# A change to a kernel

A Trainium2 kernel in raw Bass. Each change is traced through the code before it is run; then its result is given, and at the end why.

## The inputs

From the reference program:

~~~python
D_MODEL = 1024
BATCH = 1
SEQ = 1024
DEPTH = 1
DEC_BATCH = 1
DEC_SEQ = 512
PAST_LEN = 128
HEAD_DIM = 64
NA_HEADS = 8
WG_HEADS = 8
WG_KV_HEADS = 2
WG_GROUP = WG_HEADS // WG_KV_HEADS
NA_WIDTH = NA_HEADS * HEAD_DIM
WG_WIDTH = WG_HEADS * HEAD_DIM
WG_KV_WIDTH = WG_KV_HEADS * HEAD_DIM
MIX_WIDTH = NA_WIDTH + WG_WIDTH
IN_WIDTH = 3 * NA_WIDTH + WG_WIDTH + 2 * WG_KV_WIDTH
D_FF = -(-8 * D_MODEL // (3 * 256)) * 256
GRID_W = 64
NA_WIN_ROWS = 8
NA_WIN_COLS = 16
N_META = 16
WINDOW = 128
BLOCK = 128
T5_BUCKETS = 32
T5_MAX_DIST = 128
EPS = 1e-6
NEG_INF = -1e30
SPLITS = (NA_WIDTH, 2 * NA_WIDTH, 3 * NA_WIDTH, 3 * NA_WIDTH + WG_WIDTH,
          3 * NA_WIDTH + WG_WIDTH + WG_KV_WIDTH)
kernel_name = "hybrid_na_swa_encoder"
_drawn_inputs = setup_inputs
def setup_inputs(seed: int = 0) -> dict:
    key = jax.random.key(seed)
    ks = jax.random.split(key, 20)
    f32 = jnp.float32
    def nrm(k, shape, scale):
        return jax.random.normal(k, shape, f32) * scale
    def gain(k, shape):
        return 1.0 + 0.02 * jax.random.normal(k, shape, f32)
    return {
        "x_prompt": nrm(ks[0], (BATCH, SEQ, D_MODEL), 1.0),
        "x_sample": nrm(ks[1], (DEC_BATCH, DEC_SEQ, D_MODEL), 1.0),
        "meta_tokens": nrm(ks[2], (N_META, D_MODEL), 1.0),
        "t5_table": nrm(ks[3], (T5_BUCKETS, WG_HEADS), 0.1),
        "norm1_g": gain(ks[4], (DEPTH, D_MODEL)),
        "w_in": nrm(ks[5], (DEPTH, D_MODEL, IN_WIDTH), D_MODEL ** -0.5),
        "qn_a_g": gain(ks[6], (DEPTH, HEAD_DIM)),
        "kn_a_g": gain(ks[7], (DEPTH, HEAD_DIM)),
        "rpb_a": nrm(ks[8], (DEPTH, NA_HEADS, 2 * NA_WIN_ROWS - 1, 2 * NA_WIN_COLS - 1), 0.1),
        "qn_b_g": gain(ks[9], (DEPTH, HEAD_DIM)),
        "kn_b_g": gain(ks[10], (DEPTH, HEAD_DIM)),
        "sink_b": nrm(ks[11], (DEPTH, WG_HEADS), 0.5),
        "outn_a_g": gain(ks[12], (DEPTH, NA_WIDTH)),
        "outn_b_g": gain(ks[13], (DEPTH, WG_WIDTH)),
        "w_out": nrm(ks[14], (DEPTH, MIX_WIDTH, D_MODEL), MIX_WIDTH ** -0.5),
        "norm2_g": gain(ks[15], (DEPTH, D_MODEL)),
        "w_gate": nrm(ks[16], (DEPTH, D_MODEL, D_FF), D_MODEL ** -0.5),
        "w_up": nrm(ks[17], (DEPTH, D_MODEL, D_FF), D_MODEL ** -0.5),
        "w_down": nrm(ks[18], (DEPTH, D_FF, D_MODEL), D_FF ** -0.5),
    }
def setup_inputs(seed=0):
    import zlib
    import numpy as np
    out = dict(_drawn_inputs(seed))
    spreads = {}
    factors = {'qn_a_g': 4.822,
     'kn_a_g': 5.285,
     'qn_b_g': 4.968,
     'kn_b_g': 4.933,
     'sink_b': 8.0,
     'outn_a_g': 15.765,
     'outn_b_g': 15.586,
     'norm2_g': 5.117,
     't5_table': 3.443,
     'rpb_a': 3.094}
    for name, (base, spread) in spreads.items():
        noise = np.random.default_rng([zlib.crc32(name.encode()), seed]).standard_normal(out[name].shape)
        drawn = base * np.exp(spread * noise) if base else spread * noise
        out[name] = __import__('jax').numpy.asarray(drawn.astype(out[name].dtype))
    for name, factor in factors.items():
        out[name] = (out[name] * factor).astype(out[name].dtype)
    return out
~~~

## The kernel

This version passes the check below. Parts that the changes do not touch are left out, as marked.

~~~python
from contextlib import ExitStack
import numpy as np
import concourse.bass as bass
from concourse import mybir
F32 = mybir.dt.float32
F32R = mybir.dt.float32r
ALU = mybir.AluOpType
ACT = mybir.ActivationFunctionType
P = 128
D = 1024
KT = D // P
SEG = 512
NSEG = 3
# ... lines 14 to 23 left out
KEYS = MK + WIN
# ... lines 25 to 45 left out
def hybrid_encoder_layer(nc, x_prompt, x_sample, meta_tokens, t5_table, norm1_g, w_in, qn_a_g, kn_a_g,
# ... lines 47 to 57 left out
        return nc.alloc_sbuf_tensor_at(name, list(shape), dtype, offset=BASE + offset)
# ... lines 59 to 69 left out
    ident = r("ident", [P, P])
    head_mean = r("head_mean", [P, P])
    eps = r("eps", [P, 1])
# ... lines 73 to 77 left out
    ssq = r("ssq", [P, 13])
    rms = r("rms", [P, 13])
    group_rms = [r(f"group_rms{i}", [P, 2]) for i in range(2)]
    small = r.offset
    qm = r("qm", [P, NSEG, KT, SEG])
    qm_at = [small + g * KT * SEG * 4 for g in range(NSEG)]
# ... lines 84 to 115 left out
    s2 = Region(qm_at[2])
    qs = {"prompt": [[s2(f"qs_p{i}{j}", [P, 2 * SEG], F32R) for j in "hl"] for i in range(2)]}
    s2 = Region(v_at + 4 * 640 * 4)
    qs["sample"] = [[s2(f"qs_s{i}{j}", [P, SEG], F32R) for j in "hl"] for i in range(2)]
    bias = [s(f"bias{i}", [P, 3, KEYS]) for i in range(2)]
# ... lines 121 to 127 left out
    bdh, bdl = s("bdh", [P, SEG], F32R), s("bdl", [P, SEG], F32R)
# ... lines 129 to 131 left out
    s = Region(qm_at[2] + KT * SEG * 4)
    woh, wol = s("woh", [P, KT, D], F32R), s("wol", [P, KT, D], F32R)
    woraw = [s(f"woraw{i}", [P, D]) for i in range(2)]
# ... lines 135 to 140 stand in the diff
    y_at -= y_at % 32
# ... lines 142 to 154 stand in the diff
    line_a_dram = nc.dram_tensor("line_a_dram", [6, NA, LEN_A], F32, kind="Internal").ap()
    line_b_dram = nc.dram_tensor("line_b_dram", [3, NA, LEN_B], F32, kind="Internal").ap()
    table_a = nc.dram_tensor("table_a", [2, 3, NA, P, WIN], F32, kind="Internal").ap()
    table_b = nc.dram_tensor("table_b", [3, NA, P, KEYS], F32, kind="Internal").ap()
    with ExitStack() as ctx:
        bank = [ctx.enter_context(nc.psum_tensor(f"bank{i}", [P, 512], F32)) for i in range(8)]
        def sem(name):
            return ctx.enter_context(nc.semaphore(name))
# ... lines 163 to 192 left out
        root_done = sem("root_done")
# ... lines 194 to 196 left out
        k_lo = sem("k_lo")
        v_turned = sem("v_turned")
        v_hi = sem("v_hi")
        v_lo = sem("v_lo")
# ... lines 201 to 236 left out
        y_in = sem("y_in")
        ms_hi = sem("ms_hi")
        ms_lo = sem("ms_lo")
        mix_mm = sem("mix_mm")
        mix_add = sem("mix_add")
# ... lines 242 to 253 stand in the diff
        gate_hi = sem("gate_hi")
        gate_lo = sem("gate_lo")
# ... lines 256 to 259 left out
        gate_mm = sem("gate_mm")
# ... lines 261 to 268 left out
        def wait(eng, s, v):
            if not isinstance(v, int) or v > 0:
                eng.wait_ge(s, v)
        def waits_apart(eng, *waits):
            for s, v in waits:
                wait(eng, s, v)
            eng.sem_inc(passed[eng.engine], 1)
        def phase_end(eng, k):
            eng.drain().then_inc(phase_done, 1)
            eng.wait_ge(phase_done, 5 * k)
# ... lines 279 to 281 left out
            return pe.matmul(out, lhs[1], rhs[0], start=False, stop=stop, skip_group_check=True)
        def f32(ap):
# ... lines 284 to 290 stand in the diff
            first = 0 if g == 0 else 5 + 4 * (g - 1)
            src = x_of["sample"] if g == 2 else x_of["prompt"]
            t0 = 0 if g == 2 else g * SEG
            tiles = [(first + i, P, i * P, src[t0 + i * P:t0 + (i + 1) * P, :]) for i in range(4)]
            if g == 0:
                tiles.append((first + 4, META, SEG, meta_tokens[:, :]))
            return tiles
        def pairs(eng, body):
# ... lines 299 to 305 stand in the diff
            if kind == "q":
                return i * P + (0 if slot == 0 else 1536)
            if kind == "kv":
                return i * P + (512 if slot == 0 else 1024)
            return 2048 if slot == 0 else 2176
        def normed_number(g, kind, slot, i):
            return 13 * g + (2 * i + slot if kind == "q" else i + 8 if kind == "kv" else 12)
        def v_number(g, kind, i):
            return 5 * g + (i if kind == "kv" else 4)
        def units(g, kind, slot):
            u = [(0, SEG, bank[slot], bank[4 + slot])]
            if g == 0 and kind != "q":
                u.append((SEG, META, bank[2 + slot], bank[5]))
            return u
        def v_turns(g, kind):
            v = raw[1]
            if kind == "kvb" or g == 2:
                return [(v[:, t * P:(t + 1) * P], P, bank[6], t * P) for t in range(4)]
            return [(v[:, t * 64:(t + 1) * 64], 64, bank[6 + t // 4], (t % 4) * P) for t in range(8)]
# ... lines 325 to 445 left out
        def steps(eng, at_, step):
            def body(p, before):
                for hh in range(2):
                    for t in range(at_.nt):
                        step(p, hh, t, True, hh == 1 or before)
# ... lines 451 to 463 left out
        def mix_tile(i, slot):
            flat = qm[:, :, :, :].rearrange("p g k c -> p g (k c)")
            seg = flat[:, bass.ds(i // 2, 1), :].rearrange("p o (k c) -> p (o k) c", k=KT)
            return seg[:, :, bass.ds((i % 2) * 2 * P + slot * P, P)]
# ... lines 468 to 474 left out
        def _(sp):
            def norm_first(g):
                for m, rows, _, src in norm_tiles(g)[:3]:
                    sp.dma_start(xt[g][m % 3][0:rows, :], src).then_inc(x_in[m % 3], 16)
                sp.dma_start(g1[g][:, :], norm1_g.broadcast_to((P, D))).then_inc(g_in, 16)
# ... lines 480 to 500 left out
            with nc.allow_non_contiguous_dma("bias rows of 31 and per-head gains"):
                norm_first(0)
                first_weights(0)
                sp.dma_start(ident[:, :], c_ident).then_inc(const_in, 16)
# ... lines 505 to 509 left out
                sp.dma_start(sink[:, :], sink_b.broadcast_to((P, NA))).then_inc(const_in, 16)
# ... lines 511 to 549 left out
            def attention_loads(a):
# ... lines 551 to 576 left out
                phase_end(sp, END_OF[f"att{a}"])
            first_weights(1)
            norm_rest(1)
            phase_end(sp, END_OF["norm1"])
            weight_loads(1)
            phase_end(sp, END_OF["proj1"])
# ... lines 583 to 587 left out
            phase_end(sp, END_OF["norm2"])
            weight_loads(2)
            phase_end(sp, END_OF["proj2"])
            for a in (2, 3):
                attention_loads(a)
# ... lines 593 to 603 stand in the diff
                for dst, src, s_in, s_free in ((graw, gate_cols[:, :, bass.ds(f * P, P)], gate_in, gate_lo),
                                               (uraw, up_cols[:, :, bass.ds(f * P, P)], up_in, up_lo)):
                    if not first:
# ... lines 607 to 610 left out
                sp.dma_start(draw[:, :, :].rearrange("p k c -> p (k c)"),
                             w_down[0, bass.ds(f * P, P), :]).then_inc(down_in, 16)
            ffn_loads(0, True)
            with sp.Fori(1, NF) as f:
# ... lines 615 to 621 left out
        def _(pool):
            pool.memset(line_a[:, :], 0.0).then_inc(line_zero, 1)
            def project(g):
                def weight_lo(it):
                    for slot in range(2):
                        pool.wait_ge(w_hi, 18 * g + it * 2 + slot + 1)
                        pool.tensor_tensor(wl[slot][:, :, :], wraw[slot][:, :, :], f32(wh[slot][:, :, :]),
                                           ALU.subtract).then_inc(w_lo, 1)
                def body(it, kind, i):
                    if kind != "kvb":
                        weight_lo(it + 1)
# ... lines 633 to 636 left out
            def attention(a):
# ... lines 638 to 647 left out
                def masks(p, hh):
# ... lines 649 to 653 left out
                    for k in range(3):
                        b_, r_, m_ = (x.rearrange(order, k=3, c=A.cols) for x, order in (
# ... lines 656 to 693 left out
                phase_end(pool, END_OF[f"att{a}"])
# ... lines 695 to 701 left out
            for k in range(1, KT, 2):
                pool.wait_ge(wo_lo, k)
                pool.wait_ge(wo_hi, k + 1)
                pool.tensor_tensor(wol[:, k, :], woraw[k % 2][:, :], f32(woh[:, k, :]), ALU.subtract
                                   ).then_inc(wo_lo, 1)
            with pool.Fori(0, 6) as i:
                for slot in range(2):
                    waits_apart(pool, (ms_hi, i * 2 + slot + 1))
# ... lines 710 to 716 stand in the diff
                    pool.wait_ge(s_hi, f + 1)
                    pool.tensor_tensor(lo[:, :, :], rw[:, :, :], f32(hi[:, :, :]), ALU.subtract).then_inc(s_lo, 1)
            with pool.Fori(0, NF) as f:
                ffn(f, False)
        @blk.scalar
        def _(act):
            def lay_out_a(q):
                R, W = GEO["prompt" if q == 0 else "sample"]
                for c in range(W):
                    src = line_a_dram[3 * q, 0:1, PAD_A + (R - 1) * 3 * W - c:][0]
                    src = bass.AP(src.tensor, src.offset, [[LEN_A, 3 * NA], [-3 * W, R], [1, WIN]])
                    dst = table_a[q].rearrange("k h (r c) j -> (k h) r c j", c=W)[:, :, c, :]
                    act.dma_start(dst, src).then_inc(table_a_out[q], 16)
            def lay_out_b():
                for k0, n, off in ((0, MK, P - 1), (MK, WIN, LEN_BM + P - 1)):
                    src = line_b_dram[0, 0:1, off:][0]
                    src = bass.AP(src.tensor, src.offset, [[LEN_B, 3 * NA], [-1, P], [1, n]])
                    dst = table_b[:, :, :, k0:k0 + n].rearrange("k h p c -> (k h) p c")
                    act.dma_start(dst, src).then_inc(table_b_out, 16)
            def norm(g):
# ... lines 737 to 743 left out
                for k, (m, rows, c0, _) in enumerate(tiles):
                    act.wait_ge(x_in[m % 3], 16 * (m // 3 + 1))
                    act.activation(junk1[0:rows, :], xt[g][m % 3][0:rows, :], ACT.Square,
                                   accum_out=ssq[0:rows, m:m + 1]).then_inc(ss_done, 1)
                    act.wait_ge(ss_done, m + 1)
                    act.activation(rms[0:rows, m:m + 1], ssq[0:rows, m:m + 1], ACT.Sqrt, bias=eps[0:rows, :],
                                   scale=1.0 / D).then_inc(rms_done, 1)
# ... lines 751 to 756 left out
            def weight_hi(g, it, slot, free):
# ... lines 758 to 760 left out
                act.activation(wh[slot][:, :, :], wraw[slot][:, :, :], ACT.Copy).then_inc(w_hi, 1)
            def project(g):
                sq, rt = sq_of[g // 2], rt_of[g // 2]
                def body(it, kind, i):
                    normed_slots = (0, 1) if kind == "q" else (0,)
                    j0 = normed_number(g, kind, 0, i)
                    for slot in range(2):
# ... lines 768 to 772 left out
                        wait(act, normed, j0 - 1 if kind == "q" and slot == 0 and not isinstance(i, int) else j0)
                        if slot in normed_slots:
                            for u0, w, b, _ in us:
                                act.activation(raw[slot][:, u0:u0 + w], b[:, 0:w], ACT.Copy)
# ... lines 777 to 783 stand in the diff
                                src = src.rearrange("p (r t c) -> p t r c", r=8, c=W)
                                dst = dst.rearrange("p (t r c) -> p t r c", r=8, c=W)
                            op = act.activation(dst, src, ACT.Copy)
                            if g == 0:
                                src = us[1][2][:, 0:META].rearrange("p (o c) -> p o c", o=1)
                                op = act.activation(vtm[:, :].rearrange("p (o c) -> p o c", o=8),
                                                    src.broadcast_to((P, 8, META)), ACT.Copy)
                            op.then_inc(v_copied, 1)
# ... lines 792 to 798 stand in the diff
                    if kind != "q":
                        act.wait_ge(v_turned, v_number(g, kind, i) + 1)
                        for src, hi, _ in v_dests(g, kind, i):
                            op = act.activation(hi, src, ACT.Copy)
                        if g == 0:
                            c = 4 * P if kind == "kvb" else i * P
                            op = act.activation(vmh[:, bass.ds(c, P)], bank[5][:, 0:P], ACT.Copy)
                        op.then_inc(v_hi, 1)
                        act.wait_ge(normed, j0 + 1)
                        for x, hi, _, _ in k_parts(g, kind, i):
                            op = act.activation(hi, x, ACT.Copy)
                        op.then_inc(k_hi, 1)
                    if isinstance(it, int) and it == 0 and g < 2:
                        with nc.allow_non_contiguous_dma("runs of bias lines"):
# ... lines 813 to 819 left out
            def attention(a):
# ... lines 821 to 834 left out
                def step(p, hh, t, now, before):
# ... lines 836 to 842 left out
                    if b:
# ... lines 844 to 849 left out
                        wait(act, pv_done, m - b[2] + last_block - ago * nt + 1)
# ... lines 851 to 854 left out
                    if b:
                        m = A.tile(*b)
                        waits_apart(act, (inv_done, m + 1))
                        if b[2] == 0:
                            wait(act, m_turned, A.head(b[0], b[1]) - 1)
# ... lines 860 to 862 left out
                    if t == 2 and before:
# ... lines 864 to 866 left out
                        act.activation(pmh[0:rows, :], bank[2][0:rows, WIN:WIN + P], ACT.Copy).then_inc(m_hi, 1)
# ... lines 868 to 873 left out
                    if now and t == 3:
                        h = A.tile(p, hh, 0)
                        waits_apart(act, (pv_done, h if A.seq == "prompt" else h - nt))
                        act.activation(A.v_stage(hh)[0], A.v_of(p, hh)[0], ACT.Copy).then_inc(v_staged, 1)
# ... lines 878 to 894 left out
            for k in range(KT):
                act.wait_ge(wo_in[k % 2], 16 * (k // 2 + 1))
                act.activation(woraw[k % 2][:, :], woraw[k % 2][:, :], ACT.Copy,
                               scale=out_gain[:, k:k + 1]).then_inc(wo_scaled, 1)
                act.wait_ge(wo_scaled, k + 1)
                act.activation(woh[:, k, :], woraw[k % 2][:, :], ACT.Copy).then_inc(wo_hi, 1)
            def mix_hi(i, slot, first=False):
                if not first:
                    act.wait_ge(mix_mm, (i - 1) * 4 + slot * 2 + 2)
                act.activation(msh[slot][:, :, :], mix_tile(i, slot), ACT.Copy).then_inc(ms_hi, 1)
                if not first or slot:
                    waits_apart(act, (o_sum, i * 2 + slot))
                act.activation(osq[:, :, :], mix_tile(i, slot), ACT.Square).then_inc(o_sq, 1)
                act.wait_ge(o_ss, i * 2 + slot + 1)
                if not first:
                    act.wait_ge(mix_add, (i - 1) * 4 + slot * 2 + 2)
                act.activation(group_rms[slot][:, :], bank[6][:, 0:2], ACT.Sqrt, bias=eps[:, :], scale=2.0 / D
# ... lines 912 to 922 stand in the diff
                mix_hi(1, slot)
                mix_ss(0, slot, slot == 0)
            with act.Fori(2, 6) as i:
# ... lines 926 to 950 stand in the diff
                    act.wait_ge(gate_mm, f * 3 + u + 1)
                    if not first:
                        act.wait_ge(act_lo, (f - 1) * 3 + u + 1)
                    act.activation(act_f[:, u * SEG:(u + 1) * SEG], bank[u][:, :], ACT.Silu
                                   ).then_inc(silu_done, 1)
                if not last:
                    split_hi(graw, gh, gate_in, gate_mm, f * 3 + 3, f + 1, gate_hi)
                split_hi(draw, dh, down_in, down_mm, None if first else f * 24, f, down_hi)
                for u in range(3):
# ... lines 960 to 962 left out
                    act.activation(acth[:, u * SEG:(u + 1) * SEG], act_f[:, u * SEG:(u + 1) * SEG], ACT.Copy
                                   ).then_inc(act_hi, 1)
            ffn(0, True, False)
            with act.Fori(1, NF - 1) as f:
# ... lines 967 to 969 left out
        def _(dve):
            dve.memset(eps[:, :], EPS).then_inc(eps_ready, 1)
# ... lines 972 to 982 left out
            def norm(g):
                tiles = norm_tiles(g)
                dve.wait_ge(g_in, 16 * (g + 1))
                def evac(m, rows, c0):
                    for b in range(2):
# ... lines 988 to 990 left out
                        dve.tensor_tensor(htl[sl], src, f32(hth[sl]), ALU.subtract).then_inc(turned_lo, 1)
                for k, (m, rows, c0, _) in enumerate(tiles):
                    dve.wait_ge(rms_done, m + 1)
                    dve.reciprocal(rms[0:rows, m:m + 1], rms[0:rows, m:m + 1]).then_inc(rinv_done, 1)
                    dve.wait_ge(rinv_done, m + 1)
                    x = xt[g][m % 3][0:rows, :]
                    dve.scalar_tensor_tensor(out=x, in0=x, scalar=rms[0:rows, m:m + 1], in1=g1[g][0:rows, :],
                                             op0=ALU.mult, op1=ALU.mult).then_inc(xn_done, 1)
# ... lines 999 to 1004 left out
            def project(g):
                sq, rt = sq_of[g // 2], rt_of[g // 2]
                def body(it, kind, i):
                    for slot in (0, 1) if kind == "q" else (0,):
                        j = normed_number(g, kind, slot, i)
                        us = units(g, kind, slot)
                        dve.wait_ge(root_done, j + 1)
                        for u0, w, _, _ in us:
                            op = dve.reciprocal(rt[slot][:, u0:u0 + w], rt[slot][:, u0:u0 + w])
                        op.then_inc(recip_done, 1)
                        dve.wait_ge(recip_done, j + 1)
                        for u0, w, _, _ in us:
                            if kind == "q":
                                out = qm[:, g, bass.ds(i + 4 * slot, 1), :].rearrange("p o c -> p (o c)")
                                gain = gains[:, 2 * slot:2 * slot + 1]
                            else:
                                out = rt[slot][:, u0:u0 + w]
                                gain = gains[:, 1:2] if kind == "kv" else gains[:, 3:4]
                            op = dve.scalar_tensor_tensor(out=out, in0=raw[slot][:, u0:u0 + w], scalar=gain,
                                                          in1=rt[slot][:, u0:u0 + w], op0=ALU.mult, op1=ALU.mult)
                        op.then_inc(normed, 1)
                    if kind != "q":
                        dve.wait_ge(v_hi, v_number(g, kind, i) + 1)
                        for src, hi, lo in v_dests(g, kind, i):
                            op = dve.tensor_tensor(lo, src, f32(hi), ALU.subtract)
                        if g == 0:
                            c = 4 * P if kind == "kvb" else i * P
                            op = dve.tensor_tensor(vml[:, bass.ds(c, P)], bank[5][:, 0:P],
                                                   f32(vmh[:, bass.ds(c, P)]), ALU.subtract)
                        op.then_inc(v_lo, 1)
                        dve.wait_ge(k_hi, v_number(g, kind, i) + 1)
                        for x, _, lo, native in k_parts(g, kind, i):
                            op = dve.tensor_tensor(lo, x, f32(native), ALU.subtract)
                        op.then_inc(k_lo, 1)
                pairs(dve, body)
                phase_end(dve, END_OF[f"proj{g}"])
            def attention(a):
# ... lines 1042 to 1053 left out
                def biases(p, hh):
                    if A.group == "B":
# ... lines 1056 to 1058 left out
                        dve.memset(bias[hh][:, :, META + 1:MK], MASKED).then_inc(bias_full, 1)
# ... lines 1060 to 1069 left out
                def step(p, hh, t, now, before):
# ... lines 1071 to 1089 left out
                    if t == 3 and before:
                        rows = META * nt
                        dve.wait_ge(m_hi, A.head(*head_before(p, hh)) + 1)
                        dve.tensor_tensor(pml[0:rows, :], bank[2][0:rows, WIN:WIN + P], f32(pmh[0:rows, :]),
                                          ALU.subtract).then_inc(m_lo, 1)
                    b = back(A, p, hh, t, 3, now, before)
                    if b:
                        dve.wait_ge(p_hi, A.tile(*b) + 1)
                        hi, lo = A.pt_out(b[1], b[2])
                        dve.tensor_tensor(lo, bank[2 + b[2] % 2][:, 0:WIN].rearrange("p (k c) -> p k c", c=P),
                                          f32(hi), ALU.subtract).then_inc(p_lo, 1)
                    if now and hh == 1 and t == 3:
                        double_q(p + 1, 0)
                    if hh == 0 and t == 0 and before:
                        double_q(p, 1)
                steps(dve, A, step)
                phase_end(dve, END_OF[f"att{a}"])
# ... lines 1107 to 1114 left out
                attention(a)
            for k in range(0, KT, 2):
                wait(dve, wo_lo, k)
# ... lines 1118 to 1125 stand in the diff
                                      mybir.AxisListType.X, ALU.add).then_inc(o_sum, 1)
# ... lines 1127 to 1132 stand in the diff
                        yt = yt.rearrange("p o c -> p (o c)")
                        for group in range(2):
                            if group:
                                dve.wait_ge(mix_part, i * 4 + slot * 2 + half + 1)
                            op = dve.scalar_tensor_tensor(
# ... lines 1138 to 1171 stand in the diff
                        dve.wait_ge(down_mm, f * 24 + 2 * t + half + 1)
                        yt = y[:, t, half * 512:half * 512 + 512]
                        dve.tensor_tensor(yt, down_bank(t, half)[:, :], yt, ALU.add).then_inc(y_add, 1)
            def ffn(f, first):
                if not first:
                    add_down(f - 1)
                for u in range(3):
                    dve.wait_ge(up_mm, f * 3 + u + 1)
                    dve.wait_ge(silu_done, f * 3 + u + 1)
                    a_ = act_f[:, u * SEG:(u + 1) * SEG]
                    dve.tensor_tensor(a_, UP_BANKS[u][:, :], a_, ALU.mult).then_inc(act_done, 1)
                for u in range(3):
                    dve.wait_ge(act_hi, f * 3 + u + 1)
                    c = slice(u * SEG, (u + 1) * SEG)
                    dve.tensor_tensor(actl[:, c], act_f[:, c], f32(acth[:, c]), ALU.subtract).then_inc(act_lo, 1)
            ffn(0, True)
            with dve.Fori(1, NF) as f:
# ... lines 1189 to 1191 left out
        def _(pe):
# ... lines 1193 to 1199 left out
            def norm(g):
                for m, rows, _, _ in norm_tiles(g):
                    pe.wait_ge(xn_done, m + 1)
                    for b in range(2):
                        wait(pe, turned_lo, 2 * (m - 2) + b + 1)
                        for k in range(4):
                            c = (4 * b + k) * P
                            op = pe.transpose(bank[2 * (m % 2) + b][:, k * rows:(k + 1) * rows],
                                              xt[g][m % 3][0:rows, c:c + P], ident[0:rows, 0:rows])
# ... lines 1209 to 1211 left out
                phase_end(pe, END_OF[f"norm{g}"])
            def project(g):
                sq, rt = sq_of[g // 2], rt_of[g // 2]
                def products(it, kind, i, slot):
                    pe.wait_ge(w_lo, 18 * g + it * 2 + slot + 1)
                    for u0, w, b, _ in units(g, kind, slot):
                        for k in range(KT):
                            rhs = (hth[:, k, u0:u0 + w], htl[:, k, u0:u0 + w])
                            op = product(pe, b[:, 0:w], (wh[slot][:, k, :], wl[slot][:, k, :]), rhs,
                                         k == 0, k == KT - 1)
                    op.then_inc(mm_done, 1)
                def after(kind, i, slot, first=False):
                    if kind == "q" or slot == 0:
# ... lines 1225 to 1234 stand in the diff
                        op.then_inc(mean_done, 1)
                    else:
                        v = v_number(g, kind, i)
                        waits_apart(pe, (v_copied, v + 1), (v_lo, v))
                        for src, rows, b, c0 in v_turns(g, kind):
                            op = pe.transpose(b[0:rows, c0:c0 + P], src, ident[:, :])
                        if g == 0:
                            pe.wait_ge(root_done, normed_number(g, kind, 0, i) + 1)
                            op = pe.transpose(bank[5][:, 0:P], vtm[:, :], ident[:, :])
                        op.then_inc(v_turned, 1)
                def pair(it, kind, i, before, first=False):
                    products(it, kind, i, 0)
                    if before:
                        after(*before, 1)
# ... lines 1249 to 1251 left out
                with pe.Fori(1, 4) as i:
# ... lines 1253 to 1259 left out
            def attention(a):
# ... lines 1261 to 1263 left out
                def scores(p, hh, t):
# ... lines 1265 to 1268 left out
                    wait(pe, maxed, n - 1)
# ... lines 1270 to 1278 left out
                def step(p, hh, t, now, before):
# ... lines 1280 to 1286 left out
                    if b:
                        m = A.tile(*b)
                        pe.wait_ge(scaled, m + 1)
                        wait(pe, p_lo, m - 1)
# ... lines 1291 to 1304 left out
                    if b:
                        blocks = [x for x in range(nt) if A.tiles_of_block(x)[-1] == b[2]]
                        v = A.v_stage(b[1])
                        for x in blocks:
                            pe.wait_ge(p_lo, A.tile(*b) + 1)
                            if x == 0:
                                pe.wait_ge(v_staged, A.head(b[0], b[1]) + 1)
                                pe.wait_ge(v_staged_lo, A.head(b[0], b[1]) + 1)
                                wait(pe, o_out, A.head(b[0], b[1]) - 1)
# ... lines 1314 to 1317 left out
                    if t == A.add_meta and before:
# ... lines 1319 to 1321 left out
                        for x in range(nt):
                            bd = [y_[0:rows, x * HD:(x + 1) * HD] for y_ in (bdh, bdl)]
                            o = bank[4 + 2 * hp[1] + x // 4][0:HD, (x % 4) * P:(x % 4 + 1) * P]
# ... lines 1325 to 1327 left out
                phase_end(pe, END_OF[f"att{a}"])
# ... lines 1329 to 1332 left out
                attention(a)
            norm(2)
# ... lines 1335 to 1342 stand in the diff
                        if not (first and slot == 0):
                            pe.wait_ge(mix_add, i * 4 + slot * 2 + half - 1)
                        for k in range(KT):
                            if first and slot == 0 and half == 0:
                                pe.wait_ge(wo_lo, k + 1)
                            op = product(pe, bank[2 * half + k // 4][:, :],
                                         (msh[slot][:, k, :], msl[slot][:, k, :]),
                                         (woh[:, k, c], wol[:, k, c]), k % 4 == 0, k % 4 == 3)
                        op.then_inc(mix_mm, 1)
                        if half == 0:
                            pe.wait_ge(o_sum, i * 2 + slot + 1)
                            if not (first and slot == 0):
                                pe.wait_ge(o_root, i * 2 + slot)
                            for group in range(2):
                                op = pe.matmul(bank[6][:, group:group + 1], osum[slot][:, group, :],
# ... lines 1358 to 1382 stand in the diff
                    if not first:
# ... lines 1384 to 1393 stand in the diff
                pe.wait_ge(act_lo, f * 3 + 3)
                for t in range(12):
# ... lines 1396 to 1403 left out
            def ffn(f, first, second):
                gate_or_up(f, first, (gh, gl), bank[0:3], gate_lo, gate_mm, silu_done)
# ... lines 1406 to 1410 left out
            with pe.Fori(2, NF) as f:
                ffn(f, False, False)
            down(NF - 1, False)
def shape_constants():
    ident = np.eye(P, dtype=np.float32)
# ... lines 1416 to 1457 left out
        args.append(nc.dram_tensor(name, a.shape, mybir.dt.from_np(a.dtype), kind="ExternalInput").ap())
# ... lines 1459 to 1463 left out
~~~

## The check

Each version is built for the chip and then run in the instruction-level simulator with its race detector on. The run must end, and the outputs must be finite and agree with the reference within bounds. A version can fail by a data race, a semaphore race, a deadlock, NaN or inf, wrong values, a read of memory that it has not written, or a refusal by the build. The simulator fills memory that was never written with NaN and refuses most reads of bytes that still belong to an earlier tile.

## Change 1, to the kernel above

~~~diff
--- before.py
+++ after.py
@@ -135,6 +135,8 @@
     msh = [s(f"msh{i}", [P, KT, P], F32R) for i in range(2)]
     msl = [s(f"msl{i}", [P, KT, P], F32R) for i in range(2)]
     junk2 = s("junk2", [P, D])
+    xn = [s(f"xn{i}", [P, D]) for i in range(2)]
+    g2 = s("g2", [P, D])
     osq = s("osq", [P, KT, P])
     osum = [s(f"osum{i}", [P, 2, P]) for i in range(2)]
     y_at = END - BASE - 12 * D * 4
@@ -142,13 +144,12 @@
     assert s.offset <= y_at
     y = at("y", [P, 12, D], F32, y_at)
     s = Region(small)
-    h2h, h2l = s("h2h", [P, KT, NSEG * SEG], F32R), s("h2l", [P, KT, NSEG * SEG], F32R)
-    ffn_at = s.offset
+    assert s.offset == qm_at[0]
+    h2h, h2l = s("h2h", [P, NSEG, KT, SEG], F32R), s("h2l", [P, NSEG, KT, SEG], F32R)
     graw, uraw, draw = (s(n, [P, KT, P]) for n in ("graw", "uraw", "draw"))
     gh, gl, uh, ul, dh, dl = (s(n, [P, KT, P], F32R) for n in ("gh", "gl", "uh", "ul", "dh", "dl"))
     s2 = Region(s.offset)
-    xn = [s2(f"xn{i}", [P, D]) for i in range(2)]
-    g2 = s2("g2", [P, D])
+    h2t = s2("h2t", [P, KT, SEG], F32R)
     act_f = s("act_f", [P, NSEG * SEG])
     acth, actl = s("acth", [P, NSEG * SEG], F32R), s("actl", [P, NSEG * SEG], F32R)
     assert s.offset <= y_at
@@ -242,12 +243,14 @@
         mix_part = sem("mix_part")
         y_ss = sem("y_ss")
         y_root = sem("y_root")
+        h2_t = sem("h2_t")
+        h2_lo = sem("h2_lo")
+        h2_hi = sem("h2_hi")
+        turned2_out = sem("turned2_out")
         y_inv = sem("y_inv")
         g2_in = sem("g2_in")
         xn2_done = sem("xn2_done")
         turned2 = sem("turned2")
-        turned2_hi = sem("turned2_hi")
-        turned2_lo = sem("turned2_lo")
         gate_in = sem("gate_in")
         up_in = sem("up_in")
         down_in = sem("down_in")
@@ -284,7 +287,7 @@
             return ap.bitcast(F32)
         END_OF = {}
         order = ["norm0", "proj0", "norm1", "proj1", "att0", "att1",
-                 "norm2", "proj2", "att2", "att3", "mix", "mnorm"]
+                 "norm2", "proj2", "att2", "att3", "mix"]
         for i, name in enumerate(order):
             END_OF[name] = i + 1
         def norm_tiles(g):
@@ -299,7 +302,8 @@
             body(0, "q", 0)
             with eng.Fori(1, 4) as i:
                 body(i, "q", i)
-            with eng.Fori(0, 4) as i:
+            body(4, "kv", 0)
+            with eng.Fori(1, 4) as i:
                 body(i + 4, "kv", i)
             body(8, "kvb", 0)
         def columns(kind, slot, i):
@@ -593,11 +597,10 @@
             for k in range(KT):
                 wait(sp, wo_lo, k - 1)
                 sp.dma_start(woraw[k % 2][:, :], w_out[0, k * P:(k + 1) * P, :]).then_inc(wo_in[k % 2], 16)
+            sp.dma_start(g2[:, :], norm2_g.broadcast_to((P, D))).then_inc(g2_in, 16)
             sp.dma_start(y[:, 0:8, :], x_of["prompt"].rearrange("(t p) d -> p t d", p=P)).then_inc(y_in, 16)
             sp.dma_start(y[:, 8:12, :], x_of["sample"].rearrange("(t p) d -> p t d", p=P)).then_inc(y_in, 16)
             phase_end(sp, END_OF["mix"])
-            sp.dma_start(g2[:, :], norm2_g.broadcast_to((P, D))).then_inc(g2_in, 16)
-            phase_end(sp, END_OF["mnorm"])
             gate_cols = w_gate[0].rearrange("(k p) c -> p k c", p=P)
             up_cols = w_up[0].rearrange("(k p) c -> p k c", p=P)
             def ffn_loads(f, first):
@@ -710,7 +713,6 @@
                     pool.tensor_tensor(msl[slot][:, :, :], mix_tile(i, slot), f32(msh[slot][:, :, :]),
                                        ALU.subtract).then_inc(ms_lo, 1)
             phase_end(pool, END_OF["mix"])
-            phase_end(pool, END_OF["mnorm"])
             def ffn(f, first):
                 for rw, hi, lo, s_hi, s_lo in ((graw, gh, gl, gate_hi, gate_lo), (uraw, uh, ul, up_hi, up_lo),
                                                (draw, dh, dl, down_hi, down_lo)):
@@ -777,7 +779,7 @@
                                 op = act.activation(sq[slot][:, u0:u0 + w], b[:, 0:w], ACT.Square)
                             op.then_inc(squared, 1)
                         else:
-                            act.wait_ge(v_turned, v_number(g, kind, i))
+                            wait(act, v_turned, v_number(g, kind, i))
                             src, dst = us[0][2][:, 0:SEG], raw[1][:, 0:SEG]
                             if kind == "kv":
                                 W = 16 if g == 2 else 8
@@ -792,7 +794,7 @@
                     for slot in normed_slots:
                         act.wait_ge(mean_done, j0 + slot + 1)
                         if kind != "q":
-                            act.wait_ge(k_lo, v_number(g, kind, i))
+                            wait(act, k_lo, v_number(g, kind, i))
                         for u0, w, _, mb in units(g, kind, slot):
                             op = act.activation(rt[slot][:, u0:u0 + w], mb[:, 0:w], ACT.Sqrt, bias=eps[:, :])
                         op.then_inc(root_done, 1)
@@ -912,11 +914,20 @@
                                ).then_inc(o_root, 1)
             def mix_ss(i, slot, first=False):
                 tile_ = i * 2 + slot
+                act.wait_ge(mix_add, i * 4 + slot * 2 + 2)
                 if not first:
-                    act.wait_ge(y_ss, tile_)
-                act.wait_ge(mix_add, i * 4 + slot * 2 + 2)
+                    act.wait_ge(y_root, tile_)
                 act.activation(junk2[:, :], y[:, bass.ds(tile_, 1), :].rearrange("p o c -> p (o c)"), ACT.Square,
                                accum_out=ssq[:, bass.ds(tile_, 1)]).then_inc(y_ss, 1)
+                act.wait_ge(y_ss, tile_ + 1)
+                act.activation(rms[:, bass.ds(tile_, 1)], ssq[:, bass.ds(tile_, 1)], ACT.Sqrt, bias=eps[:, :],
+                               scale=1.0 / D).then_inc(y_root, 1)
+            def mix_out(i, slot):
+                for b in range(2):
+                    act.wait_ge(turned2, i * 4 + slot * 2 + b + 1)
+                    act.activation(mix_tile(i, slot)[:, 4 * b:4 * b + 4, :],
+                                   bank[4 + b][:, :].rearrange("p (k c) -> p k c", c=P), ACT.Copy
+                                   ).then_inc(turned2_out, 1)
             for slot in range(2):
                 mix_hi(0, slot, True)
             for slot in range(2):
@@ -926,25 +937,26 @@
                 for slot in range(2):
                     mix_hi(i, slot)
                     mix_ss(i - 1, slot)
+                    mix_out(i - 2, slot)
             for slot in range(2):
                 mix_ss(5, slot)
-            act.wait_ge(y_ss, 12)
-            act.activation(rms[:, 0:12], ssq[:, 0:12], ACT.Sqrt, bias=eps[:, :], scale=1.0 / D).then_inc(y_root, 1)
+                mix_out(4, slot)
+            for slot in range(2):
+                mix_out(5, slot)
             phase_end(act, END_OF["mix"])
-            with act.Fori(0, 6) as i:
-                for slot in range(2):
-                    for b in range(2):
-                        act.wait_ge(turned2, i * 4 + slot * 2 + b + 1)
-                        src = bank[2 * slot + b][:, :].rearrange("p (k c) -> p k c", c=P)
-                        act.activation(h2h[:, 4 * b:4 * b + 4, bass.ds(i * 2 * P + slot * P, P)], src, ACT.Copy
-                                       ).then_inc(turned2_hi, 1)
-            phase_end(act, END_OF["mnorm"])
             def split_hi(rw, hi, s_in, s_mm, used, f, s_hi):
                 act.wait_ge(s_in, (f + 1) * 16)
                 if used is not None:
                     act.wait_ge(s_mm, used)
                 act.activation(hi[:, :, :], rw[:, :, :], ACT.Copy).then_inc(s_hi, 1)
-            split_hi(graw, gh, gate_in, gate_mm, None, 0, gate_hi)
+            for g in range(NSEG):
+                for k in range(KT):
+                    if g:
+                        act.wait_ge(h2_hi, KT * (g - 1) + k + 1)
+                    act.activation(h2t[:, k, :], f32(h2h[:, g, k, :]), ACT.Copy).then_inc(h2_t, 1)
+                if g == 0:
+                    split_hi(graw, gh, gate_in, gate_mm, None, 0, gate_hi)
+            act.wait_ge(h2_hi, NSEG * KT)
             def ffn(f, first, last):
                 split_hi(uraw, uh, up_in, up_mm, None if first else f * 3, f, up_hi)
                 for u in range(3):
@@ -1118,8 +1130,18 @@
                 dve.wait_ge(wo_hi, k + 1)
                 dve.tensor_tensor(wol[:, k, :], woraw[k % 2][:, :], f32(woh[:, k, :]), ALU.subtract
                                   ).then_inc(wo_lo, 1)
-            dve.wait_ge(y_in, 32)
-            with dve.Fori(0, 6) as i:
+            def normed2(i, slot, first):
+                tile_ = i * 2 + slot
+                dve.wait_ge(y_root, tile_ + 1)
+                r_ = rms[:, bass.ds(tile_, 1)]
+                dve.reciprocal(r_, r_).then_inc(y_inv, 1)
+                dve.wait_ge(y_inv, tile_ + 1)
+                if not first:
+                    dve.wait_ge(turned2, tile_ * 2 - 2)
+                dve.scalar_tensor_tensor(out=xn[slot][:, :],
+                                         in0=y[:, bass.ds(tile_, 1), :].rearrange("p o c -> p (o c)"),
+                                         scalar=r_, in1=g2[:, :], op0=ALU.mult, op1=ALU.mult).then_inc(xn2_done, 1)
+            def mixed(i, before):
                 for slot in range(2):
                     dve.wait_ge(o_sq, i * 2 + slot + 1)
                     dve.tensor_reduce(osum[slot][:, :, :], osq[:, :, :].rearrange("p (g k) c -> p g c k", g=2),
@@ -1127,6 +1149,9 @@
                     dve.wait_ge(o_root, i * 2 + slot + 1)
                     dve.reciprocal(group_rms[slot][:, :], group_rms[slot][:, :]).then_inc(o_inv, 1)
                     dve.wait_ge(o_inv, i * 2 + slot + 1)
+                    if before is None and slot == 0:
+                        dve.wait_ge(y_in, 32)
+                        dve.wait_ge(g2_in, 16)
                     for half in range(2):
                         dve.wait_ge(mix_mm, i * 4 + slot * 2 + half + 1)
                         yt = y[:, bass.ds(i * 2 + slot, 1), half * 512:half * 512 + 512]
@@ -1138,34 +1163,22 @@
                                 out=yt, in0=bank[2 * half + group][:, :],
                                 scalar=group_rms[slot][:, group:group + 1], in1=yt, op0=ALU.mult, op1=ALU.add)
                             op.then_inc(mix_add if group else mix_part, 1)
-            dve.wait_ge(y_root, 1)
-            dve.reciprocal(rms[:, 0:12], rms[:, 0:12]).then_inc(y_inv, 1)
+                    if before is not None:
+                        normed2(before, slot, isinstance(before, int))
+            mixed(0, None)
+            mixed(1, 0)
+            with dve.Fori(2, 6) as i:
+                mixed(i, i - 1)
+            for slot in range(2):
+                normed2(5, slot, False)
             phase_end(dve, END_OF["mix"])
-            dve.wait_ge(g2_in, 16)
-            def evac2(i, slot):
-                for b in range(2):
-                    dve.wait_ge(turned2_hi, i * 4 + slot * 2 + b + 1)
-                    src = bank[2 * slot + b][:, :].rearrange("p (k c) -> p k c", c=P)
-                    c = bass.ds(i * 2 * P + slot * P, P)
-                    dve.tensor_tensor(h2l[:, 4 * b:4 * b + 4, c], src, f32(h2h[:, 4 * b:4 * b + 4, c]),
-                                      ALU.subtract).then_inc(turned2_lo, 1)
-            def normed2(i, slot, first):
-                if not first:
-                    dve.wait_ge(turned2, (i - 1) * 4 + slot * 2 + 2)
-                tile_ = i * 2 + slot
-                dve.scalar_tensor_tensor(out=xn[slot][:, :],
-                                         in0=y[:, bass.ds(tile_, 1), :].rearrange("p o c -> p (o c)"),
-                                         scalar=rms[:, bass.ds(tile_, 1)], in1=g2[:, :],
-                                         op0=ALU.mult, op1=ALU.mult).then_inc(xn2_done, 1)
-            for slot in range(2):
-                normed2(0, slot, True)
-            with dve.Fori(1, 6) as i:
-                for slot in range(2):
-                    evac2(i - 1, slot)
-                    normed2(i, slot, False)
-            for slot in range(2):
-                evac2(5, slot)
-            phase_end(dve, END_OF["mnorm"])
+            for g in range(NSEG):
+                for k in range(KT):
+                    dve.wait_ge(h2_t, KT * g + k + 1)
+                    x = h2h[:, g, k, :]
+                    dve.tensor_tensor(h2l[:, g, k, :], f32(x), f32(h2t[:, k, :]), ALU.subtract).then_inc(h2_lo, 1)
+                    dve.wait_ge(h2_lo, KT * g + k + 1)
+                    dve.tensor_copy(x, h2t[:, k, :]).then_inc(h2_hi, 1)
             def add_down(f):
                 for t in range(12):
                     for half in range(2):
@@ -1225,10 +1238,10 @@
                         j = normed_number(g, kind, slot, i)
                         pe.wait_ge(squared, j + 1)
                         if not (first and g == 0):
-                            pe.wait_ge(root_done, j - 1 if kind == "q" and not first else
+                            wait(pe, root_done, j - 1 if kind == "q" and not first else
                                        normed_number(g, kind, 0, i))
                         if g == 0 and kind != "q":
-                            pe.wait_ge(v_lo, v_number(g, kind, i))
+                            wait(pe, v_lo, v_number(g, kind, i))
                         for u0, w, _, mb in units(g, kind, slot):
                             op = pe.matmul(mb[:, 0:w], head_mean[:, :], sq[slot][:, u0:u0 + w],
                                            start=True, stop=True)
@@ -1335,8 +1348,10 @@
             project(2)
             for a in (2, 3):
                 attention(a)
-            def mix(i, first):
+            def mix(i, first, before):
                 for slot in range(2):
+                    if before is not None:
+                        turn2(before, slot, isinstance(before, int) and slot == 0)
                     pe.wait_ge(ms_lo, i * 2 + slot + 1)
                     for half in range(2):
                         c = slice(half * 512, half * 512 + 512)
@@ -1358,25 +1373,25 @@
                                                ones[:, 0:1], start=(group == 0), stop=True,
                                                skip_group_check=True)
                             op.then_inc(o_ss, 1)
-            mix(0, True)
-            with pe.Fori(1, 6) as i:
-                mix(i, False)
+            def turn2(i, slot, first=False):
+                pe.wait_ge(xn2_done, i * 2 + slot + 1)
+                for b in range(2):
+                    if not first:
+                        pe.wait_ge(turned2_out, i * 4 + slot * 2 + b - 1)
+                    for k in range(4):
+                        c = (4 * b + k) * P
+                        op = pe.transpose(bank[4 + b][:, k * P:(k + 1) * P], xn[slot][:, c:c + P], ident[:, :])
+                    op.then_inc(turned2, 1)
+            mix(0, True, None)
+            mix(1, False, None)
+            mix(2, False, 0)
+            with pe.Fori(3, 6) as i:
+                mix(i, False, i - 2)
+            for slot in range(2):
+                turn2(4, slot)
+            for slot in range(2):
+                turn2(5, slot)
             phase_end(pe, END_OF["mix"])
-            def turn2(i, first):
-                for slot in range(2):
-                    pe.wait_ge(xn2_done, i * 2 + slot + 1)
-                    for b in range(2):
-                        if not first:
-                            pe.wait_ge(turned2_lo, (i - 1) * 4 + slot * 2 + b + 1)
-                        for k in range(4):
-                            c = (4 * b + k) * P
-                            op = pe.transpose(bank[2 * slot + b][:, k * P:(k + 1) * P], xn[slot][:, c:c + P],
-                                              ident[:, :])
-                        op.then_inc(turned2, 1)
-            turn2(0, True)
-            with pe.Fori(1, 6) as i:
-                turn2(i, False)
-            phase_end(pe, END_OF["mnorm"])
             def gate_or_up(f, first, w, b0, s_lo, s_mm, s_read):
                 pe.wait_ge(s_lo, f + 1)
                 for u in range(3):
@@ -1384,10 +1399,11 @@
                         pe.wait_ge(s_read, (f - 1) * 3 + u + 1)
                     if s_mm is up_mm and u and not first:
                         pe.wait_ge(y_add, f * 24 - 6 + u + 2)
-                    c = slice(u * SEG, (u + 1) * SEG)
                     for k in range(KT):
+                        if first and s_mm is gate_mm:
+                            pe.wait_ge(h2_hi, u * KT + k + 1)
                         op = product(pe, b0[u][:, :], (w[0][:, k, :], w[1][:, k, :]),
-                                     (h2h[:, k, c], h2l[:, k, c]), k == 0, k == KT - 1)
+                                     (h2h[:, u, k, :], h2l[:, u, k, :]), k == 0, k == KT - 1)
                     op.then_inc(s_mm, 1)
             def down(f, first):
                 pe.wait_ge(down_lo, f + 1)
~~~

### Trace

1. Hunks in order.
- Layout: `xn`, `g2` join the mix region; `h2h`, `h2l` become `[P, NSEG, KT, SEG]` with `h2h` at `qm_at[0]`; `h2t` overlays `act_f`, `acth`, `actl`.
- Semaphores: `h2_t`, `h2_lo`, `h2_hi`, `turned2_out` in, `turned2_hi`, `turned2_lo` out.
- `mnorm` leaves `order` and all five engines.
- `pairs`: the first kv trip is peeled; four `wait_ge` become `wait`.
- SP: `g2` loads before `y`.
- ACT: `mix_ss` takes the root per tile; `mix_out` copies banks 4 and 5 into `mix_tile`; `h2t` copies precede the FFN.
- DVE: `normed2` runs inside `mixed`; a `h2l`/`h2h` split loop follows the mix.
- PE: `turn2` runs inside `mix`; gate matmuls wait on `h2_hi` and index segment `u`.

2. Space. From the end of `qm` the mix region holds woh+wol 65536, woraw 8192, msh+msl 16384, junk2 4096, xn 8192, g2 4096, osq 4096, osum 2048: 112640 bytes. With `qm` 49152 and `y` 49152 that is 210944, plus the small region. If the budget is the 208 KiB that the Trainium skill's SBUF page gives, 2048 bytes remain. `ident` and `head_mean` take 1024, `ssq`, `rms`, `group_rms` and `eps` 224, each rounded up to 32 bytes. `BASE`, `END` and five small lines are left out, so the total cannot be closed exactly. FFN side: 98304 + 36864 + 18432 = 153600, well under; `h2t` is 16384, inside the 18432 of the act buffers.

3. Phases. "mix" is number 11 and each engine keeps exactly one `phase_end` for it. The removed block took waits on `turned2_hi`, `turned2_lo` and `phase_done`; later code depends on `h2_t`/`h2_hi` instead, and no remaining line names the removed semaphores.

4. Peeled kv trip. For g=0, `v_number` is 0, so `wait` skips v_turned, k_lo and v_lo at 0. `normed_number` gives 8, as before. Slices `bass.ds(0, P)` take integers as kvb's `bass.ds(4 * P, P)` does. The trip counts 4..7 then 8 remain. ACT lines 768-772 and pool lines 633-636 are left out.

5. Can the mix pipeline lock? ACT order: hi(0,0), hi(0,1), hi(1,0), ss(0,0), hi(1,1), ss(0,1), then for i=2..5 hi(i), ss(i-1), out(i-2) per slot.
Trip 1, slot 0: PE needs ms_lo 3 and mix_add 3, then 4; DVE gives those in mixed(0). DVE then needs y_root 1; ss(0,0) needs mix_add 2. Met.
Slot 1: hi(1,1) needs o_ss 4, whose PE matmul needs o_sum 4; DVE reaches that after normed2(0,0), whose y_root came from ss(0,0), issued before hi(1,1). Met.

6. Trip i=2. PE turn2(0,0) needs xn2_done 1 and skips turned2_out. It posts turned2 1, 2; hi(2,0) proceeds on o_ss 5; ss(1,0) needs mix_add 6; out(0,0) posts turned2_out 1, 2. PE turn2(0,1) needs turned2_out 1 then 2: present before hi(2,1) needs o_ss 6. DVE normed2(1,0) is tile 2 and needs y_root 3 and turned2 2, both transposes of tile 0 out of `xn[0]`.

7. Middle and last. At i=4, normed2(3,0) is tile 6: turned2 10 is the end of tile 4, made by PE at the start of mix(4) slot 0. At the tail, turn2(4,0) needs xn2_done 9 and turned2_out 15, 16 from out(3,1). normed2(5,0) needs y_root 11 and turned2 18; out(4,0) needs 17, 18. turn2(5,1) needs turned2_out 21, 22 from out(5,0). Counts end at 24. No cycle.

8. Does `mix_out` overwrite a tile still read? It writes columns `(i % 2) * 2 * P + slot * P` of segment `i // 2`. Readers of that tile are ACT's own copy and square and pool's `msl`. The chain ms_lo, mix_mm, mix_add, y_ss, y_root, xn2_done, turned2 precedes the write. Ordered.

9. PSUM. mix products use banks 0-3, the o_ss matmul bank 6, the transposes banks 4 and 5. For tile t, half b, PE waits turned2_out 2t+b-1, which is exactly the release of (t-1, b). No PE write meets an ACT read in a bank.

10. Statistics. Sqrt waits y_ss `tile_ + 1`; the reciprocal waits y_root; the multiply waits y_inv, as needed because the Trainium skill's VectorE page says DRAIN does not make a same-engine read after write safe. `y` was written by DVE, and its reuse goes through mix_add and y_root. `junk2` is guarded by y_root `tile_`. Each of these semaphores has one incrementing engine.

11. `g2`: its DMA follows the att3 phase end, and `mixed(0, None)` waits g2_in 16 before any use.

12. Who writes `h2h` before its first read? The bytes are written under `qm` by `mix_out`; ACT reads `f32(h2h[:, g, k, :])` after the mix phase end. Layouts: `qm` is `[P, NSEG, KT, SEG]` at `small`, the same shape and address, held by `assert s.offset == qm_at[0]`. mix_tile's segment, k and column match `h2h[g, k, c]`; all 12 tiles cover the 3×512 columns. The bytes are written and finite. A refusal would need ownership by name; these are fixed-address tensors, with no slot release in the printed code.

13. Split loop. DVE waits h2_t, forms `h2l`, waits h2_lo, copies the rounded `h2t` into `h2h`, posts h2_hi. ACT reuses `h2t[:, k, :]` at g=1 only after h2_hi k+1, and h2_hi 24 precedes its first `act_f` write. The F32R operand is rewritten under its own dtype, and hi plus lo restores the value. `h2l` lies over the dead `woh`/`wol`.

14. PE at f=0 waits h2_hi `u * KT + k + 1`: 1, then 8, 16, 24 at segment ends. gate_lo 1 comes from pool after ACT's `split_hi`, placed after g=0's unblocked copies. ACT never waits on PE inside the split. Up and down matmuls follow the gate on PE in order, so they see all segments.

15. Weighing. Every new wait has an earlier supply, and the reused buffers and banks are released by counted waits. The riskiest access is the read of `h2h` over bytes written as `qm`, closed by equal shape, equal address and the mix phase end. The space margin is the other exposure, with its small region unseen. The forecast is a pass.

Verdict before the run: it passes the check (chance of passing: 72 in 100).

### Result

The version read memory that it had not written, or went out of bounds.

~~~text
RuntimeError: Attempt to read data for sbuf tensor h2h_146 (id: 103) accessed memory that's potentially conflicting with
  - qm_61 (line 58, 
~~~

## Trying a fix

The message, cut after "line 58,", says that a read through `h2h_146` met bytes that still belong to `qm_61`. `mix_out` stores the transposed tiles through `mix_tile`, a view of `qm`. After the mix phase ACT reads those bytes as `f32(h2h[:, g, k, :])`, before anything has been written through `h2h`; its first write is DVE's later `tensor_copy(x, h2t[:, k, :])`. Step 12 saw the overlay and judged equal shape and address enough, but the bytes belong to the tensor that wrote them. The change set this off with ACT's split-loop read; DVE's `f32(x)` is the same slip. Both reads have to name `qm`, while the write stays on `h2h` for the matmuls. Storing through `h2h` in `mix_out` would also match the name that is read, but needs a second tile view.

~~~diff
--- before.py
+++ after.py
@@ -954,5 +954,5 @@
                     if g:
                         act.wait_ge(h2_hi, KT * (g - 1) + k + 1)
-                    act.activation(h2t[:, k, :], f32(h2h[:, g, k, :]), ACT.Copy).then_inc(h2_t, 1)
+                    act.activation(h2t[:, k, :], qm[:, g, k, :], ACT.Copy).then_inc(h2_t, 1)
                 if g == 0:
                     split_hi(graw, gh, gate_in, gate_mm, None, 0, gate_hi)
@@ -1177,5 +1177,6 @@
                     dve.wait_ge(h2_t, KT * g + k + 1)
                     x = h2h[:, g, k, :]
-                    dve.tensor_tensor(h2l[:, g, k, :], f32(x), f32(h2t[:, k, :]), ALU.subtract).then_inc(h2_lo, 1)
+                    dve.tensor_tensor(h2l[:, g, k, :], qm[:, g, k, :], f32(h2t[:, k, :]),
+                                      ALU.subtract).then_inc(h2_lo, 1)
                     dve.wait_ge(h2_lo, KT * g + k + 1)
                     dve.tensor_copy(x, h2t[:, k, :]).then_inc(h2_hi, 1)
~~~

Both reads now name the tensor that wrote the bytes, and each block passes to `h2h` only after `h2_t` and `h2_lo` show its reads done. Addresses, counts and space are unchanged. The risk is that writing one block of `h2h` takes all of `qm`; `qs_p` at `qm_at[2]`, beside `qm` segments 0 and 1, suggests that bytes are followed singly. A race or wrong value later in the FFN could still have been hidden. A pass is expected. Chance of passing: 84 in 100.

The patched version passed the check.

The pass shows that later blocks of `qm` stay readable once earlier ones are rewritten as `h2h`. It does not test DVE's read alone, nor the other place named, a store through `h2h` in `mix_out`. `h2h` is `F32R`, and this kernel makes its rounded high parts by copying into `F32R` tensors, so a plain store there would round the value before `h2l` is formed. The patch only quiets the check: bytes, values and waits are as before, so for a chip, on which the patched version was not run, the program is the same. It gives up no overlap and no part of the change.

## Why change 1 failed

The simulator refuses most reads of bytes that still belong to another tensor; the rule is in the check's own text. Before the change, ACT wrote `h2h` itself, from PSUM, and DVE's `evac2` read it only after `turned2_hi`, so no read under that name came before a write under it.

By the printed code a chip would read the same finite fp32 bytes: one layout, one address, and the phase end orders the writes. Only the checker objects.

The trace in hindsight. Step 12 is wrong. It asked exactly the right question, then closed with "A refusal would need ownership by name; these are fixed-address tensors, with no slot release in the printed code." That left unchecked whether two separate allocations at one offset count as one tensor, although the check's text was at hand. Searching the printed code for a write named `h2h` before ACT's copy finds none, which was enough. Step 15 repeated the mistake by calling this access closed.

Step 13 also let DVE's subtract pass. Step 2's sum of 210944 recounts correctly, and the message shows that the build got past space. Steps 5 to 7 found no deadlock in the mix; the patched version keeps those lines and passes.

To carry over. When a change hands data from one fixed-address tensor to another overlaid on it, check that each read uses the name under which the bytes were last written; in this simulator equal address and shape do not carry ownership across.
